# A change to a kernel

A Trainium2 kernel in raw Bass for eight cores. Each change is traced through the code before it is run; then its result is given, and at the end why.

## The inputs

From the reference program:

~~~python
D_MODEL = 1024
BATCH = 32
SEQ = 2048
DEPTH = 2
DEC_BATCH = 16
DEC_SEQ = 32
D_MIX = D_MODEL
W_A = D_MIX // 2
W_B = D_MIX - W_A
H_A = 8
DH_A = W_A // H_A
A_CHUNK = 128
CONV_K = 31
CONV_STATE = CONV_K - 1
D_IN = 3 * W_A + 3 * W_B
ALPHA = (2 * DEPTH) ** 0.25
BETA = (8 * DEPTH) ** -0.25
LN_EPS = 1e-5
def setup_inputs(seed: int = 0) -> dict:
    key = jax.random.key(seed)
    ks = jax.random.split(key, 16)
    f32 = jnp.float32
    nrm = lambda k, s: jax.random.normal(k, s, dtype=f32)
    return {
        "x_prompt": nrm(ks[0], (BATCH, SEQ, D_MODEL)),
        "x_sample": nrm(ks[1], (DEC_BATCH, DEC_SEQ, D_MODEL)),
        "cache_conv": 0.5 * nrm(ks[2], (DEPTH, DEC_BATCH, CONV_STATE, W_B)),
        "w_in": nrm(ks[3], (DEPTH, D_MODEL, D_IN)) * D_MODEL ** -0.5,
        "a_ln_g": 1.0 + 0.02 * nrm(ks[4], (DEPTH, W_A)),
        "a_ln_b": 0.02 * nrm(ks[5], (DEPTH, W_A)),
        "a_ws": nrm(ks[6], (DEPTH, H_A, A_CHUNK, A_CHUNK)) * (0.5 * A_CHUNK ** -0.5),
        "a_bias": 1.0 + 0.02 * nrm(ks[7], (DEPTH, H_A, A_CHUNK)),
        "b_conv_w": nrm(ks[8], (DEPTH, CONV_K, W_B)) * CONV_K ** -0.5,
        "b_conv_b": 0.02 * nrm(ks[9], (DEPTH, W_B)),
        "b_ln_g": 1.0 + 0.02 * nrm(ks[10], (DEPTH, W_B)),
        "b_ln_b": 0.02 * nrm(ks[11], (DEPTH, W_B)),
        "w_out": nrm(ks[12], (DEPTH, D_MIX, D_MODEL)) * (D_MIX ** -0.5 * BETA),
        "post_ln_g": 1.0 + 0.02 * nrm(ks[13], (DEPTH, D_MODEL)),
        "post_ln_b": 0.02 * nrm(ks[14], (DEPTH, D_MODEL)),
    }
~~~

## The kernel

This version passes the check below. Parts that the changes do not touch are left out, as marked.

~~~python
import contextlib
import numpy as np
import concourse.bass as bass
import concourse.mybir as mybir
from concourse.bass_utils import run_bass_kernel_spmd
F32 = mybir.dt.float32
BF16 = mybir.dt.bfloat16
I32 = mybir.dt.int32
AF = mybir.ActivationFunctionType
ALU = mybir.AluOpType
NCORES = 8
D = 1024
DEPTH = 2
SEQ = 2048
DEC_SEQ = 32
WA = 512
CONV_K = 31
HIST = 30
ALPHA = float((2 * DEPTH) ** 0.25)
LN_EPS = 1e-5
TT = 512
NBANK = 8
WBLOCKS = {"bg": 2048, "bv": 1536, "gb": 2560, "v": 512, "u": 0, "ga": 1024, "o0": 0, "o1": 512}
WNAMES = list(WBLOCKS)
class Unit:
    def __init__(self, n, layer, tile, first, last, sample, nj, pt, row0, segs, seqs):
        self.n, self.layer, self.tile = n, layer, tile
        self.first, self.last, self.sample = first, last, sample
        self.nj, self.pt, self.row0, self.segs, self.seqs = nj, pt, row0, segs, seqs
        self.T = sum(k for _, k in segs)
class Ring:
    def __init__(self, size):
        self.size, self.uses, self.at, self.emptied = size, [], {}, {"A": 0, "D": 0}
    def add(self, key, eng):
        self.emptied[eng] += 1
        self.at[key] = len(self.uses)
        self.uses.append((eng, self.emptied[eng]))
    def buf(self, key):
        return self.at[key] % self.size
    def full(self, key):
        return self.at[key] + 1
    def empty(self, key):
        return self.uses[self.at[key]][1]
    def before(self, key):
        i = self.at[key] - self.size
        return self.uses[i] if i >= 0 else None
def build_nc(n_seq=4, seq_len=SEQ, n_samp=2):
    assert seq_len % TT == 0
    nc = bass.Bass("TRN2", target_bir_lowering=False)
    dr = lambda name, shape, dt=F32, kind="ExternalInput": nc.dram_tensor(name, shape, dt, kind=kind).ap()
    tiles_per_seq = seq_len // TT
    n_tiles = n_seq * tiles_per_seq
    NS = n_samp * DEC_SEQ
    NTOK = n_tiles * TT + NS
# ... lines 55 to 77 left out
    units = []
# ... lines 79 to 86 left out
    NU = len(units)
    LU = NU // DEPTH
    J, SB, CV = [0], [0], [0]
    CH = [[0] for _ in range(4)]
    for un in units:
        J.append(J[-1] + un.nj)
        SB.append(SB[-1] + 16 * 16 * len(un.segs))
        CV.append(CV[-1] + (len(un.segs) if un.last else 0))
        for j in range(4):
            CH[j].append(CH[j][-1] + (1 if j < un.nj else 0))
    LASTS = [0]
    for un in units:
        LASTS.append(LASTS[-1] + int(un.last))
    pb = Ring(NBANK)
    def ring_out(p):
        for i in range(2 * p.nj):
            pb.add((p.n, "out", i), "D")
    for un in units:
        n = un.n
        for m in range(4):
            pb.add((n, "bg", m), "A")
        for m in range(4):
            pb.add((n, "bv", m), "D")
        if n:
            ring_out(units[n - 1])
        for m in range(4):
            pb.add((n, "conv", m), "A")
        for m in range(4):
            pb.add((n, "gb", m), "A")
        pb.add((n, "mean", 0), "A")
        pb.add((n, "sq", 0), "D")
        for j in range(un.nj):
            pb.add((n, "v", j), "A")
        for m in range(4):
            pb.add((n, "u", m), "A")
        for m in range(4):
            pb.add((n, "ga", m), "A")
        if n == 0:
            for l in range(DEPTH):
                pb.add(("bt", l), "D")
        for m in range(4):
            pb.add((n, "sgu", m), "D")
    ring_out(units[-1])
    es = contextlib.ExitStack()
    with es:
        sb = lambda name, shape, dt=F32: es.enter_context(nc.sbuf_tensor(name, shape, dt))
        sem = lambda name: es.enter_context(nc.semaphore("s_" + name))
        s_grp = sem("grp")
        s_ev = {"A": sem("ev_act"), "D": sem("ev_dve")}
        s_tril = sem("tril")
        s_cw = sem("cw")
        s_vec = sem("vec")
        s_cch = sem("cch")
        s_bt0 = sem("bt0")
        s_avb = sem("avb")
# ... lines 142 to 148 left out
        s_wmk = sem("wmk")
        s_vbb = sem("vbb")
        s_w = {b: sem("w_" + b) for b in WNAMES}
        s_xT = [sem(f"xT{i}") for i in range(2)]
# ... lines 153 to 158 left out
        s_sb = sem("sb")
# ... lines 160 to 167 left out
        s_vn = sem("vn")
# ... lines 169 to 176 left out
        s_sq = sem("sq")
# ... lines 178 to 181 left out
        W = {b: sb("w_" + b, [128, 8, 512], BF16) for b in WNAMES}
# ... lines 183 to 187 left out
        vn = sb("vn", [128, 4, WA], BF16)
        a2T = sb("a2T", [128, 4, 544], BF16)
        Sb = sb("Sb", [128, 16, 540], BF16)
        sgb = sb("sgb", [128, 4, TT])
        cT = sb("cT", [128, 4, TT])
        cbf = sb("cbf", [128, 4, TT], BF16)
        csq = sb("csq", [128, 4, TT], BF16)
# ... lines 195 to 207 left out
        sm4 = sb("sm4", [128, 4])
        Wst = sb("Wst", [128, 16, 8, 32], BF16)
        wTt = sb("wTt", [128, DEPTH, 16, 8])
        WmT = [sb(f"WmT{l}", [128, 8, 128], BF16) for l in range(DEPTH)]
        WmTs = [sb(f"WmTs{l}", [64, 2, 8, 32], BF16) for l in range(DEPTH)]
        Bt = [sb(f"Bt{l}", [128, 4, 128]) for l in range(DEPTH)]
        pg = sb("pg", [128, D])
        pbb = sb("pbb", [128, D])
        cvec = sb("cvec", [128, DEPTH, 4, 4])
        trilb = sb("trilb", [128, 128], BF16)
        i32m = sb("i32m", [128, 32])
        onesb = sb("onesb", [128, 128], BF16)
        agc, cbc, bgc, bbc = (lambda l, m: cvec[:, l, 0, m:m + 1]), (lambda l, m: cvec[:, l, 1, m:m + 1]), \
            (lambda l, m: cvec[:, l, 2, m:m + 1]), (lambda l, m: cvec[:, l, 3, m:m + 1])
        tril_f = mean_sb[:, 0:128]
        avb_f = [sgb[:, l, :] for l in range(DEPTH)]
        vbb = [vn[:, l, :] for l in range(DEPTH)]
        junk = nt_a[:].bitcast(BF16).rearrange("p (b t) -> p b t", t=TT)
        half = lambda t, h: t[:, 2 * h:2 * h + 2, :].rearrange("p m t -> p (m t)").bitcast(F32)
        tmpd = [half(cbf, 0), half(cbf, 1), half(csq, 0), half(csq, 1)]
        avg_s, avb_s = xres[1][0:NS, 0:WA], xres[1][0:NS, WA:2 * WA]
        ostage = xres[2][0:NS, 0:WA]
        banks = [es.enter_context(nc.psum_tensor(f"pb{i}", [128, 512], F32)) for i in range(NBANK)]
        bank = lambda key: banks[pb.buf(key)]
        def views(un):
            if un.sample:
                return (a2T[:, :, 0:128].rearrange("p m (s c) -> p m s c", c=64),
                        Sb[:, :, 0:120].rearrange("p g (s c) -> p g s c", c=60))
            return a2T[:, :, :].unsqueeze(2), Sb[:, :, :].unsqueeze(2)
        def xT_ready(n):
            if n < LU:
                return s_xT[n % 2], 16 * (n // 2 + 1)
            return s_xTt[n % 2], 16 * len([i for i in range(LU, n + 1) if i % 2 == n % 2])
        def pe_free(e, key):
            if pb.before(key):
                eng, c = pb.before(key)
                e.wait_ge(s_ev[eng], c)
        def pe_in_block(e, un, kind):
            x = xT[un.n % 2]
            if un.n % LU == 0:
                e.wait_ge(s_w[kind], 16 * (un.layer + 1))
            for m in range(4):
                key = (un.n, kind, m)
                pe_free(e, key)
                for k in range(8):
                    ins = e.matmul(bank(key)[:, 0:un.T], lhsT=W[kind][:, k, 128 * m:128 * m + 128], rhs=x[:, k, 0:un.T],
                                   start=(k == 0), stop=(k == 7))
                ins.then_inc(s_grp, 1)
        def pe_v(e, un):
            x = xT[un.n % 2]
            if un.n % LU == 0:
                e.wait_ge(s_w["v"], 16 * (un.layer + 1))
            for j in range(un.nj):
                key = (un.n, "v", j)
                pe_free(e, key)
                for k in range(8):
                    ins = e.matmul(bank(key)[:un.pt, :], lhsT=x[:, k, 128 * j:128 * j + un.pt], rhs=W["v"][:, k, :],
                                   start=(k == 0), stop=(k == 7))
                ins.then_inc(s_grp, 1)
        def pe_conv(e, un):
            a2v, Sv = views(un)
            if un.n % LU == 0:
                e.wait_ge(s_wst, un.layer + 1)
            e.wait_ge(s_sb, SB[un.n + 1])
            for m in range(4):
                key = (un.n, "conv", m)
                pe_free(e, key)
                for s, (c0, w) in enumerate(un.segs):
                    for mm in range(8):
                        for g in range(4):
                            ins = e.matmul(bank(key)[32 * g:32 * g + 32, c0:c0 + w], lhsT=Wst[:, 4 * m + g, mm, :],
                                           rhs=Sv[:, 4 * m + g, s, 4 * mm:4 * mm + w], start=(mm == 0), stop=(mm == 7),
                                           tile_position=(0, 32 * g))
                ins.then_inc(s_grp, 1)
        def pe_stats(e, un):
            for kind, src in [("mean", cbf), ("sq", csq)]:
                key = (un.n, kind, 0)
                pe_free(e, key)
                e.wait_ge(s_ev["A"], pb.empty((un.n, "conv", 3)))
                for m in range(4):
                    ins = e.matmul(bank(key)[:, 0:un.T], lhsT=onesb[:], rhs=src[:, m, 0:un.T], start=(m == 0), stop=(m == 3))
                ins.then_inc(s_grp, 1)
        def pe_bias(e):
            for l in range(DEPTH):
                key = ("bt", l)
                pe_free(e, key)
                e.wait_ge(s_wmk, l + 1)
                e.wait_ge(s_vbb, l + 1)
                for m in range(4):
                    for hh in range(2):
                        h = 2 * m + hh
                        ins = e.matmul(bank(key)[64 * hh:64 * hh + 64, 128 * m:128 * m + 128], lhsT=vbb[l][:, 64 * h:64 * h + 64],
                                       rhs=WmT[l][:, h, :], start=True, stop=True, tile_position=(0, 64 * hh))
                ins.then_inc(s_grp, 1)
        def pe_sgu(e, un):
            l = un.layer
            if un.sample and l == 0:
                e.wait_ge(s_wmts, 16 * 2 * DEPTH)
            e.wait_ge(s_vn, J[un.n + 1])
            for m in range(4):
                key = (un.n, "sgu", m)
                pe_free(e, key)
                if un.sample:
                    for s, (c0, w) in enumerate(un.segs):
                        for hh in range(2):
                            h = 2 * m + hh
                            ins = e.matmul(bank(key)[64 * hh:64 * hh + 64, c0:c0 + w], lhsT=vn[0:64, 0, 64 * h:64 * h + 64],
                                           rhs=WmTs[l][0:64, s, h, 0:w], start=True, stop=True, tile_position=(0, 64 * hh))
                else:
                    for j in range(un.nj):
                        for hh in range(2):
                            h = 2 * m + hh
                            ins = e.matmul(bank(key)[64 * hh:64 * hh + 64, 128 * j:128 * j + 128],
                                           lhsT=vn[:, j, 64 * h:64 * h + 64], rhs=WmT[l][:, h, :], start=True, stop=True,
                                           tile_position=(0, 64 * hh))
                ins.then_inc(s_grp, 1)
        def pe_out(e, un):
            if un.n % LU == 0:
                e.wait_ge(s_w["o0"], 16 * (un.layer + 1))
                e.wait_ge(s_w["o1"], 16 * (un.layer + 1))
            e.wait_ge(s_ya, 4 * un.n + 4)
            e.wait_ge(s_yb, 4 * un.n + 4)
            for j in range(un.nj):
                for n2 in range(2):
                    key = (un.n, "out", 2 * j + n2)
                    pe_free(e, key)
                    for k in range(8):
                        ins = e.matmul(bank(key)[:un.pt, :], lhsT=yT[:, k, 128 * j:128 * j + un.pt],
                                       rhs=W["o0" if n2 == 0 else "o1"][:, k, :], start=(k == 0), stop=(k == 7))
                    ins.then_inc(s_grp, 1)
        def pe_program(e):
            e.wait_ge(s_set, 4)
            for un in units:
                n = un.n
                e.wait_ge(*xT_ready(n))
                pe_in_block(e, un, "bg")
                pe_in_block(e, un, "bv")
                if n:
                    pe_out(e, units[n - 1])
                pe_conv(e, un)
                pe_in_block(e, un, "gb")
                pe_stats(e, un)
                pe_v(e, un)
                pe_in_block(e, un, "u")
                pe_in_block(e, un, "ga")
                if n == 0:
                    pe_bias(e)
                pe_sgu(e, un)
            pe_out(e, units[-1])
        def act_cs(e, un):
            n, l, T = un.n, un.layer, un.T
            for m in range(4):
                e.wait_ge(s_cn, 8 * n + 2 * m + 2)
                e.activation(out=cT[:, m, 0:T], in_=cT[:, m, 0:T], func=AF.Silu, scale=bgc(l, m),
                             bias=bbc(l, m)).then_inc(s_cs, 1)
        def act_out(e, un):
            n, PT = un.n, un.pt
            for j in range(un.nj):
                for n2 in range(2):
                    key = (n, "out", 2 * j + n2)
                    e.wait_ge(s_ev["D"], pb.empty(key))
                    if J[n] + j:
                        e.wait_ge(s_sq, 2 * (J[n] + j) + n2 - 1)
                    e.activation(out=junk[:PT, n2, :], in_=xres[j][:PT, 512 * n2:512 * n2 + 512], func=AF.Square,
                                 accum_out=pst[:PT, j, 1, n2:n2 + 1]).then_inc(s_sq, 1)
        def act_unit(e, un):
            n, l, T, nj, PT = un.n, un.layer, un.T, un.nj, un.pt
            for m in range(4):
                key = (n, "bg", m)
                e.wait_ge(s_grp, pb.full(key))
                if n:
                    e.wait_ge(s_um, 4 * (n - 1) + m + 1)
                e.activation(out=tmpa[m][:, 0:T], in_=bank(key)[:, 0:T], func=AF.Tanh, scale=0.5).then_inc(s_ev["A"], 1)
            if n:
                act_out(e, units[n - 1])
                e.wait_ge(s_yb, 4 * n)
                e.wait_ge(s_ya, 4 * n)
            else:
                e.wait_ge(s_vec, 16)
                e.wait_ge(s_vbb, DEPTH)
            for m in range(4):
                key = (n, "conv", m)
                e.wait_ge(s_grp, pb.full(key))
                e.activation(out=cT[:, m, 0:T], in_=bank(key)[:, 0:T], func=AF.Identity, bias=cbc(l, m), scale=1.0)
                e.activation(out=csq[:, m, 0:T], in_=bank(key)[:, 0:T], func=AF.Square, bias=cbc(l, m), scale=1.0)
                e.activation(out=cbf[:, m, 0:T], in_=bank(key)[:, 0:T], func=AF.Identity, bias=cbc(l, m),
                             scale=1.0).then_inc(s_ev["A"], 1)
            for m in range(4):
                key = (n, "gb", m)
                e.wait_ge(s_grp, pb.full(key))
                e.activation(out=sgb[:, m, 0:T], in_=bank(key)[:, 0:T], func=AF.Silu).then_inc(s_ev["A"], 1)
            key = (n, "mean", 0)
            e.wait_ge(s_grp, pb.full(key))
            if n:
                e.wait_ge(s_sq, 2 * J[n])
            e.copy(out=mean_sb[:, 0:T], in_=bank(key)[:, 0:T])
            e.activation(out=nt_a[:, 0:T], in_=bank(key)[:, 0:T], func=AF.Square).then_inc(s_ev["A"], 1)
            e.wait_ge(s_ev["D"], pb.empty((n, "bv", 3)))
            for j in range(nj):
                key = (n, "v", j)
                e.wait_ge(s_grp, pb.full(key))
                e.activation(out=tmpa[j][:PT, :], in_=bank(key)[:PT, :], func=AF.Gelu).then_inc(s_ev["A"], 1)
            for m in range(4):
                key = (n, "u", m)
                e.wait_ge(s_grp, pb.full(key))
                e.activation(out=tTt[:, m, 0:T], in_=bank(key)[:, 0:T], func=AF.Gelu).then_inc(s_ev["A"], 1)
            e.wait_ge(s_vsh, n + 1)
            if n == 0:
                e.wait_ge(s_grp, pb.full(("bt", DEPTH - 1)))
            for j in range(nj):
                e.activation(out=vn[:PT, j, :], in_=tmpa[j][:PT, :], func=AF.Identity, scale=sm1[:PT, j:j + 1],
                             bias=sm4[:PT, j:j + 1]).then_inc(s_vn, 1)
            if un.sample:
                e.wait_ge(s_xst[2], 16 * CH[2][n])
                if CH[2][min(n, LU)]:
                    e.wait_ge(s_xbst[2], 16 * CH[2][min(n, LU)])
                e.activation(out=ostage, in_=tmpa[0][:PT, :], func=AF.Identity, scale=sm1[:PT, 0:1],
                             bias=sm4[:PT, 0:1]).then_inc(s_vf, 1)
                e.wait_ge(s_vf, l + 1)
            e.wait_ge(s_vn, J[n + 1])
            for m in range(4):
                key = (n, "ga", m)
                e.wait_ge(s_grp, pb.full(key))
                e.activation(out=tmpa[m][:, 0:T], in_=bank(key)[:, 0:T], func=AF.Silu).then_inc(s_ev["A"], 1)
            act_cs(e, un)
        def act_program(e):
            for un in units:
                act_unit(e, un)
            act_out(e, units[-1])
        def dve_wst(e, l):
            e.scalar_tensor_tensor(
                out=Wst[:].rearrange("p g m c -> p (g m) c"),
                in0=wTt[:, l].rearrange("p g m -> p (g m)").unsqueeze(2).broadcast_to([128, 128, 32]), scalar=0.5,
                in1=i32m[:].unsqueeze(1).broadcast_to([128, 128, 32]), op0=ALU.mult, op1=ALU.mult).then_inc(s_wst, 1)
        def dve_prologue(e):
            e.memset(onesb[:], 1.0 / 512.0).then_inc(s_set, 1)
            e.memset(a2T[:], 0.0).then_inc(s_set, 1)
            e.memset(WmTs[0][:], 0.0).then_inc(s_set, 1)
            e.memset(WmTs[1][:], 0.0).then_inc(s_set, 1)
            e.wait_ge(s_cw, 16 * 2)
            dve_wst(e, 0)
            e.wait_ge(s_tril, 16)
            e.tensor_copy(out=trilb[:], in_=tril_f).then_inc(s_trb, 1)
        def dve_bias_operands(e):
            e.wait_ge(s_trb, 1)
            e.wait_ge(s_avb, 16 * DEPTH)
            for l in range(DEPTH):
                e.tensor_copy(out=vbb[l], in_=avb_f[l]).then_inc(s_vbb, 1)
            e.wait_ge(s_wm, 16 * DEPTH)
            for l in range(DEPTH):
                e.tensor_tensor(out=WmT[l][:], in0=WmT[l][:], in1=trilb[:].unsqueeze(1).broadcast_to([128, 8, 128]),
                                op=ALU.mult).then_inc(s_wmk, 1)
        def dve_bias(e):
            for l in range(DEPTH):
                key = ("bt", l)
                e.wait_ge(s_bt0, 16 * 2 * DEPTH)
                e.wait_ge(s_grp, pb.full(key))
                e.tensor_tensor(out=Bt[l][:], in0=bank(key)[:, :].rearrange("p (m q) -> p m q", q=128), in1=Bt[l][:],
                                op=ALU.add).then_inc(s_ev["D"], 1)
            e.wait_ge(s_ev["D"], pb.empty(("bt", DEPTH - 1)))
        def dve_yb(e, un):
            n, T = un.n, un.T
            for m in range(4):
                e.wait_ge(s_cs, 4 * n + m + 1)
                e.tensor_tensor(out=yT[:, 4 + m, 0:T], in0=cT[:, m, 0:T], in1=sgb[:, m, 0:T], op=ALU.mult).then_inc(s_yb, 1)
        def dve_norm(e, un, j):
            n, PT = un.n, un.pt
            xr = xres[j]
            e.wait_ge(s_ps, J[n] + j + 1)
            e.scalar_tensor_tensor(out=xr[:PT, :], in0=xr[:PT, :], scalar=psc[:PT, j, 0:1], in1=pg[:PT, :],
                                   op0=ALU.subtract, op1=ALU.mult).then_inc(s_wb, 1)
            e.wait_ge(s_wb, J[n] + j + 1)
            e.scalar_tensor_tensor(out=xr[:PT, :], in0=xr[:PT, :], scalar=prs[:PT, j:j + 1], in1=pbb[:PT, :],
                                   op0=ALU.mult, op1=ALU.add).then_inc(s_xo, 1)
        def dve_out(e, un):
            n, PT = un.n, un.pt
            for j in range(un.nj):
                for n2 in range(2):
                    key = (n, "out", 2 * j + n2)
                    e.wait_ge(s_grp, pb.full(key))
                    if n2 == 0:
                        e.wait_ge(s_xload[j], 16 * CH[j][n + 1])
                    e.scalar_tensor_tensor(out=xres[j][:PT, 512 * n2:512 * n2 + 512], in0=xres[j][:PT, 512 * n2:512 * n2 + 512],
                                           scalar=ALPHA, in1=bank(key)[:PT, :], op0=ALU.mult, op1=ALU.add,
                                           accum_out=pst[:PT, j, 0, n2:n2 + 1]).then_inc(s_ev["D"], 1)
                if j == 0 and n % LU == 0:
                    e.wait_ge(s_pg, 16 * 2 * (un.layer + 1))
                if j:
                    dve_norm(e, un, j - 1)
            dve_norm(e, un, un.nj - 1)
            if un.sample:
                l = un.layer
                e.wait_ge(s_avl, 16 * 2 * (l + 1))
                e.wait_ge(s_vf, l + 1)
                e.tensor_tensor(out=ostage, in0=ostage, in1=avg_s, op=ALU.mult).then_inc(s_vfd, 1)
                e.wait_ge(s_vfd, 2 * l + 1)
                e.tensor_tensor(out=ostage, in0=ostage, in1=avb_s, op=ALU.add).then_inc(s_vfd, 1)
        def dve_bv(e, un):
            n, segs = un.n, un.segs
            a2v, Sv = views(un)
            e.wait_ge(s_hist, n + 1)
            if un.last and CV[n]:
                e.wait_ge(s_ocs, 16 * CV[n])
            for m in range(4):
                key = (n, "bv", m)
                e.wait_ge(s_ev["A"], pb.empty((n, "bg", m)))
                e.wait_ge(s_grp, pb.full(key))
                for s, (c0, w) in enumerate(segs):
                    ins = e.scalar_tensor_tensor(out=a2v[:, m, s, HIST:HIST + w], in0=tmpa[m][:, c0:c0 + w], scalar=1.0,
                                                 in1=bank(key)[:, c0:c0 + w], op0=ALU.add, op1=ALU.mult)
                if un.last:
                    for s, (c0, w) in enumerate(segs):
                        ins = e.scalar_tensor_tensor(out=alast[:, m, s, :], in0=tmpa[m][:, c0 + w - 32:c0 + w], scalar=1.0,
                                                     in1=bank(key)[:, c0 + w - 32:c0 + w], op0=ALU.add, op1=ALU.mult)
                ins.then_inc(s_ev["D"], 1)
        def dve_rstd(e, un):
            n, T = un.n, un.T
            key = (n, "sq", 0)
            e.wait_ge(s_ev["A"], pb.empty((n, "mean", 0)))
            e.wait_ge(s_grp, pb.full(key))
            e.scalar_tensor_tensor(out=nt_a[:, 0:T], in0=bank(key)[:, 0:T], scalar=LN_EPS, in1=nt_a[:, 0:T],
                                   op0=ALU.add, op1=ALU.subtract).then_inc(s_ev["D"], 1)
            x, y = nt_a[:, 0:T], rstd_b[:, 0:T]
            ta, xh = tmpd[0][:, 0:T], tmpd[2][:, 0:T]
            r0 = 9 * n
            e.wait_ge(s_ev["D"], pb.empty(key))
            e.tensor_scalar(out=y.bitcast(I32), in0=x.bitcast(I32), scalar1=1, scalar2=None,
                            op0=ALU.arith_shift_right).then_inc(s_rs, 1)
            e.wait_ge(s_rs, r0 + 1)
            e.tensor_scalar(out=y.bitcast(I32), in0=y.bitcast(I32), scalar1=-1, scalar2=0x5f3759df, op0=ALU.mult,
                            op1=ALU.add).then_inc(s_rs, 1)
            e.tensor_scalar(out=xh, in0=x, scalar1=-0.5, scalar2=None, op0=ALU.mult).then_inc(s_rs, 1)
            for it in range(2):
                e.wait_ge(s_rs, r0 + 3 * it + 3)
                e.tensor_tensor(out=ta, in0=y, in1=y, op=ALU.mult).then_inc(s_rs, 1)
                e.wait_ge(s_rs, r0 + 3 * it + 4)
                e.tensor_tensor(out=ta, in0=ta, in1=xh, op=ALU.mult).then_inc(s_rs, 1)
                e.wait_ge(s_rs, r0 + 3 * it + 5)
                e.scalar_tensor_tensor(out=y, in0=ta, scalar=1.5, in1=y, op0=ALU.add, op1=ALU.mult).then_inc(s_rs, 1)
        def dve_vstats(e, un):
            n, nj, PT = un.n, un.nj, un.pt
            for j in range(nj):
                e.wait_ge(s_ev["A"], pb.empty((n, "v", j)))
                e.bn_stats(out=st6v[:PT, j, :], in_=tmpa[j][:PT, :]).then_inc(s_bn, 1)
                e.wait_ge(s_bn, J[n] + j + 1)
                e.bn_aggr(out=mv[:PT, j, :], in_=st6v[:PT, j, :]).then_inc(s_mv, 1)
            e.wait_ge(s_vrs, n + 1)
            e.wait_ge(s_mv, J[n + 1])
            e.scalar_tensor_tensor(out=sm4[:PT, 0:nj], in0=mv[:PT, 0:nj, 0], scalar=-1.0, in1=sm1[:PT, 0:nj],
                                   op0=ALU.mult, op1=ALU.mult).then_inc(s_vsh, 1)
        def dve_cnorm(e, un):
            n, T = un.n, un.T
            e.wait_ge(s_rs, 9 * n + 9)
            for m in range(4):
                e.tensor_tensor(out=cT[:, m, 0:T], in0=cT[:, m, 0:T], in1=mean_sb[:, 0:T], op=ALU.subtract).then_inc(s_cn, 1)
                e.wait_ge(s_cn, 8 * n + 2 * m + 1)
                e.tensor_tensor(out=cT[:, m, 0:T], in0=cT[:, m, 0:T], in1=rstd_b[:, 0:T], op=ALU.mult).then_inc(s_cn, 1)
        def dve_sgu(e, un):
            n, l, T = un.n, un.layer, un.T
            lc = un.segs[0][1] if un.sample else 128
            for m in range(4):
                key = (n, "sgu", m)
                e.wait_ge(s_grp, pb.full(key))
                e.scalar_tensor_tensor(
                    out=tmpd[m][:, 0:T].rearrange("p (c q) -> p c q", q=lc),
                    in0=bank(key)[:, 0:T].rearrange("p (c q) -> p c q", q=lc), scalar=agc(l, m),
                    in1=Bt[l][:, m, 0:lc].unsqueeze(1).broadcast_to([128, T // lc, lc]), op0=ALU.mult,
                    op1=ALU.add).then_inc(s_ev["D"], 1)
        def dve_program(e):
            dve_prologue(e)
            for un in units:
                n = un.n
                if n == LU:
                    e.wait_ge(s_grp, pb.full((n - 1, "conv", 3)))
                    dve_wst(e, 1)
                dve_bv(e, un)
                if n == 0:
                    dve_bias_operands(e)
                if n:
                    dve_out(e, units[n - 1])
                dve_rstd(e, un)
                dve_vstats(e, un)
                dve_cnorm(e, un)
                if n == 0:
                    dve_bias(e)
                dve_sgu(e, un)
                dve_yb(e, un)
            dve_out(e, units[-1])
        def pool_weight(e, l, b):
            if l:
                last = {"o0": ("out", 2 * units[LU - 1].nj - 2), "o1": ("out", 2 * units[LU - 1].nj - 1),
                        "v": ("v", units[LU - 1].nj - 1)}.get(b, (b, 3))
                e.wait_ge(s_grp, pb.full((LU - 1,) + last))
            e.dma_start(out=W[b][:], in_=wb[l, WNAMES.index(b)]).then_inc(s_w[b], 16)
        def pool_xT(e, n):
            un = units[n]
            if n >= 2:
                e.wait_ge(s_grp, pb.full((n - 2, "ga", 3)))
            src = xsT if un.sample else xpT[un.tile]
            e.dma_start(out=xT[n % 2][:, :, 0:un.T], in_=src).then_inc(s_xT[n % 2], 16)
        def pool_hist(e, un):
            n = un.n
            a2v, Sv = views(un)
            if n:
                e.wait_ge(s_sb, SB[n])
            else:
                e.wait_ge(s_set, 4)
            if un.sample:
                e.wait_ge(s_cch, 16)
                e.tensor_scalar(out=a2v[:, :, :, 0:HIST], in0=chs[:, un.layer], scalar1=2.0, scalar2=None,
                                op0=ALU.mult).then_inc(s_hist, 1)
            elif un.first:
                e.memset(a2T[:, :, 0:HIST], 0.0).then_inc(s_hist, 1)
            else:
                e.tensor_copy(out=a2T[:, :, 0:HIST], in_=a2T[:, :, TT:TT + HIST]).then_inc(s_hist, 1)
        def pool_out(e, un):
            n, PT = un.n, un.pt
            for j in range(un.nj):
                c0 = 5 * (J[n] + j)
                e.wait_ge(s_ev["D"], pb.empty((n, "out", 2 * j + 1)))
                e.wait_ge(s_sq, 2 * (J[n] + j) + 2)
                e.tensor_tensor(out=psc[:PT, j, 0:2], in0=pst[:PT, j, :, 0], in1=pst[:PT, j, :, 1], op=ALU.add).then_inc(s_pc, 1)
                e.wait_ge(s_pc, c0 + 1)
                e.tensor_scalar(out=psc[:PT, j, 0:2], in0=psc[:PT, j, 0:2], scalar1=1.0 / D, scalar2=None,
# ... lines 632 to 635 left out
                e.tensor_scalar(out=psc[:PT, j, 3:4], in0=psc[:PT, j, 1:2], scalar1=LN_EPS, scalar2=None,
                                op0=ALU.add).then_inc(s_pc, 1)
                e.wait_ge(s_pc, c0 + 4)
                e.tensor_tensor(out=psc[:PT, j, 3:4], in0=psc[:PT, j, 3:4], in1=psc[:PT, j, 2:3],
# ... lines 640 to 647 left out
        def pool_vrstd(e, un):
            n, nj, PT = un.n, un.nj, un.pt
            e.wait_ge(s_mv, J[n + 1])
            if n:
                e.wait_ge(s_vn, J[n])
                if units[n - 1].sample:
                    e.wait_ge(s_vf, units[n - 1].layer + 1)
            e.tensor_scalar(out=sm0[:PT, 0:nj], in0=mv[:PT, 0:nj, 1], scalar1=LN_EPS, scalar2=None,
                            op0=ALU.add).then_inc(s_veps, 1)
            e.wait_ge(s_veps, n + 1)
            e.tensor_tensor(out=sm1[:PT, 0:nj], in0=sm0[:PT, 0:nj], in1=mhalf[:PT, 0:nj], op=ALU.pow).then_inc(s_vrs, 1)
        def pool_ya(e, un):
            n, T = un.n, un.T
            for m in range(4):
                e.wait_ge(s_ev["A"], pb.empty((n, "ga", m)))
                e.tensor_tensor(out=tTt[:, m, 0:T], in0=tTt[:, m, 0:T], in1=tmpa[m][:, 0:T], op=ALU.mult).then_inc(s_um, 1)
            for m in range(4):
                e.wait_ge(s_ev["D"], pb.empty((n, "sgu", m)))
                e.wait_ge(s_um, 4 * n + m + 1)
                e.tensor_tensor(out=yT[:, m, 0:T], in0=tmpd[m][:, 0:T], in1=tTt[:, m, 0:T], op=ALU.mult).then_inc(s_ya, 1)
        def pool_program(e):
            pool_weight(e, 0, "bg")
            pool_xT(e, 0)
            pool_weight(e, 0, "bv")
            e.memset(mhalf[:], -0.5).then_inc(s_mh, 1)
            pool_hist(e, units[0])
            pool_weight(e, 0, "gb")
            for l in range(DEPTH):
                e.dma_start(out=WmT[l][:], in_=a_wsT[l]).then_inc(s_wm, 16)
            for b in ["v", "u", "ga", "o0", "o1"]:
                pool_weight(e, 0, b)
            e.wait_ge(s_mh, 1)
            for un in units:
                n = un.n
                if n + 1 < LU:
                    pool_xT(e, n + 1)
                if n == LU - 1:
                    pool_weight(e, 1, "bg")
                    pool_weight(e, 1, "bv")
                if n:
                    pool_out(e, units[n - 1])
                if n + 1 < NU:
                    if un.last:
                        e.wait_ge(s_ev["D"], pb.empty((n, "bv", 3)))
                        ns = len(un.segs)
                        e.tensor_scalar(out=alast[:, :, 0:ns, :], in0=alast[:, :, 0:ns, :], scalar1=0.5, scalar2=None,
                                        op0=ALU.mult).then_inc(s_al, 1)
                    pool_hist(e, units[n + 1])
                elif un.last:
                    e.wait_ge(s_ev["D"], pb.empty((n, "bv", 3)))
                    e.tensor_scalar(out=alast[:, :, 0:1, :], in0=alast[:, :, 0:1, :], scalar1=0.5, scalar2=None,
                                    op0=ALU.mult).then_inc(s_al, 1)
                if n == LU - 1:
                    pool_weight(e, 1, "gb")
                if n == LU:
                    pool_weight(e, 1, "o0")
                    pool_weight(e, 1, "o1")
                pool_vrstd(e, un)
                if n == LU - 1:
                    pool_weight(e, 1, "v")
                    pool_weight(e, 1, "u")
                    pool_weight(e, 1, "ga")
                pool_ya(e, un)
            pool_out(e, units[-1])
        def sp_prologue(e):
# ... lines 713 to 716 left out
            for l in range(DEPTH):
                e.dma_start(out=avb_f[l], in_=a_ln_b[l].partition_broadcast(128)).then_inc(s_avb, 16)
            for l in range(DEPTH):
                for hh in range(2):
# ... lines 721 to 724 left out
        def sp_params(e, l):
            e.dma_start(out=pg[:], in_=post_ln_g[l].partition_broadcast(128)).then_inc(s_pg, 16)
            e.dma_start(out=pbb[:], in_=post_ln_b[l].partition_broadcast(128)).then_inc(s_pg, 16)
        def sp_xT(e, n):
            un, src = units[n], units[n - LU]
            e.wait_ge(s_grp, pb.full((n - 2, "ga", 3)))
            for j in range(src.nj):
                e.wait_ge(s_xbst[j], 16 * CH[j][src.n + 1])
            e.dma_start_transpose(out=xT[n % 2][:, :, 0:un.T], in_=x1b[un.row0:un.row0 + un.T, :]).then_inc(s_xTt[n % 2], 16)
        def sp_shuffle(e, un):
            n, segs = un.n, un.segs
            a2v, Sv = views(un)
            ncol = segs[0][1] + 28
            e.wait_ge(s_ev["D"], pb.empty((n, "bv", 3)))
            if n:
                e.wait_ge(s_grp, pb.full((n - 1, "conv", 3)))
            for s in range(4):
                for q in range(4):
                    for sg in range(len(segs)):
                        e.dma_start(out=Sv[32 * s:32 * s + 32, :, sg, 0:ncol].rearrange("p (m f) c -> p m f c", f=4)[:, :, q, :],
                                    in_=a2v[32 * q:32 * q + 32, :, sg, s:s + ncol]).then_inc(s_sb, 16)
        def sp_store(e, un):
            n, PT = un.n, un.pt
# ... lines 748 to 757 left out
            if un.sample:
                e.wait_ge(s_vfd, 2 * un.layer + 2)
                e.dma_start(out=nav[un.layer], in_=ostage).then_inc(s_ovs, 16)
        def sp_xload(e, un):
            n, PT = un.n, un.pt
            for j in range(un.nj):
# ... lines 764 to 767 left out
                if n and units[n - 1].sample:
                    e.wait_ge(s_ovs, 16 * (units[n - 1].layer + 1))
                if un.layer == 0:
                    src = xs if un.sample else xp[r:r + PT, :]
# ... lines 772 to 775 left out
            if un.sample:
                if CH[1][n]:
                    e.wait_ge(s_xst[1], 16 * CH[1][n])
                    e.wait_ge(s_xbst[1], 16 * CH[1][min(n, LU)])
                e.dma_start(out=avg_s, in_=a_ln_g[un.layer].partition_broadcast(NS)).then_inc(s_avl, 16)
                e.dma_start(out=avb_s, in_=a_ln_b[un.layer].partition_broadcast(NS)).then_inc(s_avl, 16)
        def sp_program(e):
            sp_prologue(e)
# ... lines 784 to 813 left out
                def _(e):
                    pe_program(e)
                @block.scalar
                def _(e):
                    act_program(e)
                @block.vector
                def _(e):
                    dve_program(e)
                @block.gpsimd
                def _(e):
                    pool_program(e)
                @block.sync
                def _(e):
                    sp_program(e)
    return nc
_CONSTS = None
def _consts():
    global _CONSTS
    if _CONSTS is None:
        k = np.arange(128)
        _CONSTS = {
            "c_tril": (k[:, None] <= k[None, :]).astype(np.float32),
            "c_i32": (k[:, None] % 32 == np.arange(32)[None, :]).astype(np.float32),
        }
    return _CONSTS
_NC_CACHE = {}
def kernel(x_prompt, x_sample, cache_conv, w_in, a_ln_g, a_ln_b, a_ws, a_bias, b_conv_w, b_conv_b,
# ... lines 841 to 859 left out
    key = (n_seq, seq_len, n_samp)
    if key not in _NC_CACHE:
# ... lines 862 to 876 left out
    R = res.results
# ... lines 878 to 886 left out
~~~

## The check

Each version is built for the chip and then run in the instruction-level simulator with its race detector on. The run must end, and the outputs must be finite and agree with the reference within bounds. A version can fail by a data race, a semaphore race, a deadlock, NaN or inf, wrong values, a read of memory that it has not written, or a refusal by the build. The simulator fills memory that was never written with NaN and refuses most reads of bytes that still belong to an earlier tile.

## Change 1, to the kernel above

~~~diff
--- before.py
+++ after.py
@@ -107,23 +107,29 @@
             pb.add((n, "bg", m), "A")
         for m in range(4):
             pb.add((n, "bv", m), "D")
+        for m in range(4):
+            pb.add((n, "gb", m), "A")
         if n:
             ring_out(units[n - 1])
-        for m in range(4):
-            pb.add((n, "conv", m), "A")
-        for m in range(4):
-            pb.add((n, "gb", m), "A")
-        pb.add((n, "mean", 0), "A")
-        pb.add((n, "sq", 0), "D")
+            for m in range(4):
+                pb.add((n, "conv", m), "A")
         for j in range(un.nj):
             pb.add((n, "v", j), "A")
+        if n:
+            pb.add((n, "mean", 0), "A")
+            pb.add((n, "sq", 0), "D")
         for m in range(4):
             pb.add((n, "u", m), "A")
+        if n == 0:
+            for l in range(DEPTH):
+                pb.add(("bt", l), "D")
         for m in range(4):
             pb.add((n, "ga", m), "A")
         if n == 0:
-            for l in range(DEPTH):
-                pb.add(("bt", l), "D")
+            for m in range(4):
+                pb.add((n, "conv", m), "A")
+            pb.add((n, "mean", 0), "A")
+            pb.add((n, "sq", 0), "D")
         for m in range(4):
             pb.add((n, "sgu", m), "D")
     ring_out(units[-1])
@@ -220,8 +226,8 @@
         agc, cbc, bgc, bbc = (lambda l, m: cvec[:, l, 0, m:m + 1]), (lambda l, m: cvec[:, l, 1, m:m + 1]), \
             (lambda l, m: cvec[:, l, 2, m:m + 1]), (lambda l, m: cvec[:, l, 3, m:m + 1])
         tril_f = mean_sb[:, 0:128]
-        avb_f = [sgb[:, l, :] for l in range(DEPTH)]
-        vbb = [vn[:, l, :] for l in range(DEPTH)]
+        avb_f = [cT[:, l, :] for l in range(DEPTH)]
+        vbb = [csq[:, l, :] for l in range(DEPTH)]
         junk = nt_a[:].bitcast(BF16).rearrange("p (b t) -> p b t", t=TT)
         half = lambda t, h: t[:, 2 * h:2 * h + 2, :].rearrange("p m t -> p (m t)").bitcast(F32)
         tmpd = [half(cbf, 0), half(cbf, 1), half(csq, 0), half(csq, 1)]
@@ -342,16 +348,21 @@
                 e.wait_ge(*xT_ready(n))
                 pe_in_block(e, un, "bg")
                 pe_in_block(e, un, "bv")
+                pe_in_block(e, un, "gb")
                 if n:
                     pe_out(e, units[n - 1])
-                pe_conv(e, un)
-                pe_in_block(e, un, "gb")
-                pe_stats(e, un)
-                pe_v(e, un)
-                pe_in_block(e, un, "u")
-                pe_in_block(e, un, "ga")
-                if n == 0:
+                    pe_conv(e, un)
+                    pe_v(e, un)
+                    pe_stats(e, un)
+                    pe_in_block(e, un, "u")
+                    pe_in_block(e, un, "ga")
+                else:
+                    pe_v(e, un)
+                    pe_in_block(e, un, "u")
                     pe_bias(e)
+                    pe_in_block(e, un, "ga")
+                    pe_conv(e, un)
+                    pe_stats(e, un)
                 pe_sgu(e, un)
             pe_out(e, units[-1])
         def act_cs(e, un):
@@ -370,21 +381,29 @@
                         e.wait_ge(s_sq, 2 * (J[n] + j) + n2 - 1)
                     e.activation(out=junk[:PT, n2, :], in_=xres[j][:PT, 512 * n2:512 * n2 + 512], func=AF.Square,
                                  accum_out=pst[:PT, j, 1, n2:n2 + 1]).then_inc(s_sq, 1)
-        def act_unit(e, un):
-            n, l, T, nj, PT = un.n, un.layer, un.T, un.nj, un.pt
+        def act_bg(e, un):
+            n, T = un.n, un.T
             for m in range(4):
                 key = (n, "bg", m)
                 e.wait_ge(s_grp, pb.full(key))
                 if n:
                     e.wait_ge(s_um, 4 * (n - 1) + m + 1)
                 e.activation(out=tmpa[m][:, 0:T], in_=bank(key)[:, 0:T], func=AF.Tanh, scale=0.5).then_inc(s_ev["A"], 1)
+        def act_gb(e, un):
+            n, T = un.n, un.T
             if n:
-                act_out(e, units[n - 1])
                 e.wait_ge(s_yb, 4 * n)
+            for m in range(4):
+                key = (n, "gb", m)
+                e.wait_ge(s_grp, pb.full(key))
+                e.activation(out=sgb[:, m, 0:T], in_=bank(key)[:, 0:T], func=AF.Silu).then_inc(s_ev["A"], 1)
+        def act_conv(e, un):
+            n, l, T = un.n, un.layer, un.T
+            if n:
                 e.wait_ge(s_ya, 4 * n)
             else:
                 e.wait_ge(s_vec, 16)
-                e.wait_ge(s_vbb, DEPTH)
+                e.wait_ge(s_grp, pb.full(("bt", DEPTH - 1)))
             for m in range(4):
                 key = (n, "conv", m)
                 e.wait_ge(s_grp, pb.full(key))
@@ -392,29 +411,31 @@
                 e.activation(out=csq[:, m, 0:T], in_=bank(key)[:, 0:T], func=AF.Square, bias=cbc(l, m), scale=1.0)
                 e.activation(out=cbf[:, m, 0:T], in_=bank(key)[:, 0:T], func=AF.Identity, bias=cbc(l, m),
                              scale=1.0).then_inc(s_ev["A"], 1)
-            for m in range(4):
-                key = (n, "gb", m)
-                e.wait_ge(s_grp, pb.full(key))
-                e.activation(out=sgb[:, m, 0:T], in_=bank(key)[:, 0:T], func=AF.Silu).then_inc(s_ev["A"], 1)
+        def act_mean(e, un):
+            n, T = un.n, un.T
             key = (n, "mean", 0)
             e.wait_ge(s_grp, pb.full(key))
             if n:
                 e.wait_ge(s_sq, 2 * J[n])
             e.copy(out=mean_sb[:, 0:T], in_=bank(key)[:, 0:T])
             e.activation(out=nt_a[:, 0:T], in_=bank(key)[:, 0:T], func=AF.Square).then_inc(s_ev["A"], 1)
+        def act_v(e, un):
+            n, PT = un.n, un.pt
             e.wait_ge(s_ev["D"], pb.empty((n, "bv", 3)))
-            for j in range(nj):
+            for j in range(un.nj):
                 key = (n, "v", j)
                 e.wait_ge(s_grp, pb.full(key))
                 e.activation(out=tmpa[j][:PT, :], in_=bank(key)[:PT, :], func=AF.Gelu).then_inc(s_ev["A"], 1)
+        def act_u(e, un):
+            n, T = un.n, un.T
             for m in range(4):
                 key = (n, "u", m)
                 e.wait_ge(s_grp, pb.full(key))
                 e.activation(out=tTt[:, m, 0:T], in_=bank(key)[:, 0:T], func=AF.Gelu).then_inc(s_ev["A"], 1)
+        def act_vn(e, un):
+            n, l, PT = un.n, un.layer, un.pt
             e.wait_ge(s_vsh, n + 1)
-            if n == 0:
-                e.wait_ge(s_grp, pb.full(("bt", DEPTH - 1)))
-            for j in range(nj):
+            for j in range(un.nj):
                 e.activation(out=vn[:PT, j, :], in_=tmpa[j][:PT, :], func=AF.Identity, scale=sm1[:PT, j:j + 1],
                              bias=sm4[:PT, j:j + 1]).then_inc(s_vn, 1)
             if un.sample:
@@ -424,11 +445,32 @@
                 e.activation(out=ostage, in_=tmpa[0][:PT, :], func=AF.Identity, scale=sm1[:PT, 0:1],
                              bias=sm4[:PT, 0:1]).then_inc(s_vf, 1)
                 e.wait_ge(s_vf, l + 1)
+        def act_ga(e, un):
+            n, T = un.n, un.T
             e.wait_ge(s_vn, J[n + 1])
             for m in range(4):
                 key = (n, "ga", m)
                 e.wait_ge(s_grp, pb.full(key))
                 e.activation(out=tmpa[m][:, 0:T], in_=bank(key)[:, 0:T], func=AF.Silu).then_inc(s_ev["A"], 1)
+        def act_unit(e, un):
+            n = un.n
+            act_bg(e, un)
+            act_gb(e, un)
+            if n:
+                act_out(e, units[n - 1])
+                act_conv(e, un)
+                act_v(e, un)
+                act_mean(e, un)
+                act_u(e, un)
+                act_vn(e, un)
+                act_ga(e, un)
+            else:
+                act_v(e, un)
+                act_u(e, un)
+                act_vn(e, un)
+                act_ga(e, un)
+                act_conv(e, un)
+                act_mean(e, un)
             act_cs(e, un)
         def act_program(e):
             for un in units:
@@ -544,13 +586,15 @@
                 e.tensor_tensor(out=ta, in0=ta, in1=xh, op=ALU.mult).then_inc(s_rs, 1)
                 e.wait_ge(s_rs, r0 + 3 * it + 5)
                 e.scalar_tensor_tensor(out=y, in0=ta, scalar=1.5, in1=y, op0=ALU.add, op1=ALU.mult).then_inc(s_rs, 1)
-        def dve_vstats(e, un):
+        def dve_vbn(e, un):
             n, nj, PT = un.n, un.nj, un.pt
             for j in range(nj):
                 e.wait_ge(s_ev["A"], pb.empty((n, "v", j)))
                 e.bn_stats(out=st6v[:PT, j, :], in_=tmpa[j][:PT, :]).then_inc(s_bn, 1)
                 e.wait_ge(s_bn, J[n] + j + 1)
                 e.bn_aggr(out=mv[:PT, j, :], in_=st6v[:PT, j, :]).then_inc(s_mv, 1)
+        def dve_vshift(e, un):
+            n, nj, PT = un.n, un.nj, un.pt
             e.wait_ge(s_vrs, n + 1)
             e.wait_ge(s_mv, J[n + 1])
             e.scalar_tensor_tensor(out=sm4[:PT, 0:nj], in0=mv[:PT, 0:nj, 0], scalar=-1.0, in1=sm1[:PT, 0:nj],
@@ -581,15 +625,18 @@
                     e.wait_ge(s_grp, pb.full((n - 1, "conv", 3)))
                     dve_wst(e, 1)
                 dve_bv(e, un)
-                if n == 0:
-                    dve_bias_operands(e)
                 if n:
                     dve_out(e, units[n - 1])
-                dve_rstd(e, un)
-                dve_vstats(e, un)
+                    dve_vbn(e, un)
+                    dve_rstd(e, un)
+                    dve_vshift(e, un)
+                else:
+                    dve_bias_operands(e)
+                    dve_vbn(e, un)
+                    dve_vshift(e, un)
+                    dve_bias(e)
+                    dve_rstd(e, un)
                 dve_cnorm(e, un)
-                if n == 0:
-                    dve_bias(e)
                 dve_sgu(e, un)
                 dve_yb(e, un)
             dve_out(e, units[-1])
@@ -666,21 +713,26 @@
                 e.wait_ge(s_um, 4 * n + m + 1)
                 e.tensor_tensor(out=yT[:, m, 0:T], in0=tmpd[m][:, 0:T], in1=tTt[:, m, 0:T], op=ALU.mult).then_inc(s_ya, 1)
         def pool_program(e):
+            pool_xT(e, 0)
             pool_weight(e, 0, "bg")
-            pool_xT(e, 0)
             pool_weight(e, 0, "bv")
             e.memset(mhalf[:], -0.5).then_inc(s_mh, 1)
             pool_hist(e, units[0])
             pool_weight(e, 0, "gb")
             for l in range(DEPTH):
                 e.dma_start(out=WmT[l][:], in_=a_wsT[l]).then_inc(s_wm, 16)
-            for b in ["v", "u", "ga", "o0", "o1"]:
+            for b in ["v", "u", "ga"]:
                 pool_weight(e, 0, b)
             e.wait_ge(s_mh, 1)
             for un in units:
                 n = un.n
+                if n == 0:
+                    e.wait_ge(s_sb, SB[1])
                 if n + 1 < LU:
                     pool_xT(e, n + 1)
+                if n == 0:
+                    pool_weight(e, 0, "o0")
+                    pool_weight(e, 0, "o1")
                 if n == LU - 1:
                     pool_weight(e, 1, "bg")
                     pool_weight(e, 1, "bv")
~~~

### Trace

1. The hunks, in order.
- Ring: `gb` moves ahead of `ring_out`. For n>0 the order is conv, v, mean/sq, u, ga, sgu. For n=0 it is v, u, bt, ga, conv, mean/sq, sgu.
- Aliases: `avb_f` moves from `sgb` to `cT`, and `vbb` moves from `vn` to `csq`.
- `pe_program`: reordered, with a separate branch for n=0.
- ACT: `act_unit` is split into helpers and reordered. The `s_yb` wait goes to `act_gb` and the `s_ya` wait to `act_conv`. The bt wait goes from the vn block to `act_conv`, replacing `s_vbb`.
- DVE: `dve_vstats` is split into `dve_vbn` and `dve_vshift`. For n=0 `dve_bias` runs before `dve_rstd`.
- Pool: `pool_xT(e, 0)` goes first. A wait on `SB[1]` is added, and `o0`/`o1` load after it.

2. Does each engine evict in ring order, as `s_ev` counts need?
- A, n=0: the ring gives bg, gb, v, u, ga, conv, mean. ACT runs bg, gb, v, u, vn (no `s_ev`), ga, conv, mean.
- A, n>0: the ring gives bg, gb, conv, v, mean, u, ga. ACT matches, since `act_out` and `act_vn` raise only `s_sq`, `s_vn` and `s_vf`.
- D, n=0: bv, bt, sq, sgu. DVE runs bv, bias, rstd, sgu.
- D, n>0: bv, out(n-1), sq, sgu. DVE runs bv, out, vbn, rstd, vshift, cnorm, sgu.
- PE issues in the same order as the ring in both branches, so `full(key)` is right too.

3. Banks for n=0: bg 0-3, bv 4-7, gb 0-3, v 4-7, u 0-3, bt 4-5, ga 6,7,0,1, conv 2-5, mean 6, sq 7, sgu 0-3. That is 36 uses.
- Question: does a bank wait close a cycle? conv2 and conv3 need bt0 and bt1 freed by DVE, and `dve_bias` follows `dve_vshift`.
- vshift needs `s_vrs`; Pool needs `s_mv`; `dve_vbn` needs the v evictions. None needs conv.
- mean in bank 6 needs ga0, whose ACT read follows `act_vn`, and that needs only `s_vsh`. The chain is acyclic.

4. Banks for n=1, starting at use 36: bg 4-7, bv 0-3, gb 4-7, out 0-7, conv 0-3, v 4-7, mean 0, sq 1, u 2-5, ga 6,7,0,1, sgu 2-5.
- out4 needs gb0 evicted. `act_gb` now precedes `act_out`, so it does not wait for out.
- ga3 needs sq freed. `dve_rstd` waits `pb.empty((n, "mean", 0))`, and ACT runs mean before u and vn.
- vshift comes after rstd, and `act_vn` waits for it only after mean and u. The next unit's bg takes banks 6,7,0,1 behind ga. A one-tile sample shortens out and v but keeps the same engine orders, so the dependencies do not reverse.

5. Does the n=0 bias block wait on something later? `pe_bias` needs `s_wmk` and `s_vbb`, both from `dve_bias_operands`, which stands before `dve_vbn`. Its inputs are DMA loads, and WmT is issued on Pool before the v weight. Pool's new `e.wait_ge(s_sb, SB[1])` needs shuffle(0), which needs bv(0). That needs xT 0, bg and bv weights and hist(0), all issued earlier on Pool. `pool_hist(units[1])` has the same wait before `pool_vrstd`, so only xT 1, `o0` and `o1` become newly delayed. SP's exact order is left out; the printed `sp_shuffle` waits for none of these.

6. Is the `SB[1]` count exact? Unit 1's shuffle increments `s_sb` only after bv(1), which needs hist(1), which Pool does after this wait. PE's n=0 wait in `pe_conv` now comes later, but `sp_shuffle` for n=1 waits `pb.full((n - 1, "conv", 3))`. No increment of unit 1 can meet either wait.

7. The `avb_f` alias: `cT[:, l, :]` is [128, 512] fp32, as the `sgb` slice was. The printed DMA writes through `avb_f[l]`, and DVE reads after `s_avb` reaches 32. Can `act_conv` overwrite cT too early? It waits for bt1 in `s_grp`; PE waited `s_vbb` = 2 for bt1, and DVE raised that on completing its copies. The removed direct wait is covered transitively. `act_gb` at n=0 writes `sgb`, which no longer stages anything.

8. The `vbb` alias: `csq[:, l, :]` is [128, 512] bf16. csq rows 0 and 1 are also `tmpd[2]`.
- DVE writes them, PE reads them for bt, then `act_conv` writes csq after bt1.
- `dve_rstd` uses `tmpd[2]` only after sq is full, hence after PE has read csq and cbf.
- `act_vn` lost its bt wait, but `vn` no longer holds the bias operand.

9. `tril_f` in `mean_sb`: DVE waits `s_trb` before raising `s_vbb`. `act_mean` follows `act_conv`'s bt wait, which covers that read. `cvec` is first needed by conv bias, after `s_vec`. DVE's `agc` read follows the ACT mean eviction through `dve_rstd`.

10. Later-unit overwrites.
- `act_gb` waits `s_yb` = 4n before replacing `sgb`, and that same wait precedes the cT write in `act_conv`.
- `act_conv` waits `s_ya` = 4n before cbf/csq, protecting Pool's `tmpd` reads. `act_u` comes later, so `tTt` is free too.
- `act_v` overwrites tmpa only after bv3. `act_vn` follows all bn reads through `s_vsh`, and `act_ga` waits `s_vn`.
- Moving vbn before rstd leaves mv safe: the previous vshift waited on Pool's `s_vrs`, which follows Pool's mv read.
- `mean_sb` is rewritten only after ACT's previous `act_cs` waited for all eight `s_cn` increments of that unit.
- `nt_a` is rewritten after `s_sq`, and act_out's junk write there follows previous out evictions, hence the earlier rstd.

11. Weights and x. All xT readers (bg, bv, gb, v, u, ga) still end at ga3, which `pool_xT` and `sp_xT` test. For layer 1, PE reaches gb(LU) before out(LU-1). Pool issues the gb load in iteration LU-1, waiting gb3 of LU-1, not out. `o0`/`o1` load in iteration LU after their out groups, and those groups follow gb(LU) without needing the new weights. No cycle results.

12. Bias values: `dve_bias` still ends with `pb.empty(("bt", DEPTH - 1))`, before rstd and sgu, so Bt is complete at its first read. The Trainium skill's PSUM page says a start flag clears bits over a bank's written quadrants, not data; bt and sgu groups are single start/stop matmuls, so nothing accumulated is lost. conv and stats keep their own accumulation loops unchanged.

13. No printed line yields a fault. The riskiest new access is ACT's n=0 write of cT and csq over the staged bias operands, closed by `e.wait_ge(s_grp, pb.full(("bt", DEPTH - 1)))`. The residual risk is in the left-out SP program. The forecast is a pass.

Verdict before the run: it passes the check (chance of passing: 90 in 100).

### Result

The version passed the check. It also gave the right result on a Trainium2 chip.

## Why change 1 passed

A near version failed with a data race:

~~~text
RaceCondition: Single-core race (core 0)
WRITE(sgb) without proper synchronization with prior op READ(sgb) which is DVE instruction #11, but this WRITE is only synchronized with DVE instructions through #4.
Prior Instruction I-19768 : DVE TensorCopy out=[dt.bfloat16@csq_set:[[2048, 128], [1, 512]]] in=[dt.float32@sgb_set:[[2048, 128], [1, 512]]]  update:S[s_vbb]++1
Current Instruction I-16235 : ACT Activation out=[dt.float32@sgb_set:[[2048, 128], [1, 512]]] in=[dt.float32@pb0_set:[[512, 128], [1, 512]], 0, 1, 0] func=ActivationFunctionType.Silu  update:S[s_ev_act]++1
~~~

From that version to this one:

~~~diff
--- before.py
+++ after.py
@@ -227,5 +227,5 @@
             (lambda l, m: cvec[:, l, 2, m:m + 1]), (lambda l, m: cvec[:, l, 3, m:m + 1])
         tril_f = mean_sb[:, 0:128]
-        avb_f = [sgb[:, l, :] for l in range(DEPTH)]
+        avb_f = [cT[:, l, :] for l in range(DEPTH)]
         vbb = [csq[:, l, :] for l in range(DEPTH)]
         junk = nt_a[:].bitcast(BF16).rearrange("p (b t) -> p b t", t=TT)
~~~

The place most easily broken is unit 0's staging of the bias operands. `act_gb` now runs before conv, and at `n == 0` it waits only for `s_grp` before writing `sgb`. Before the change, the `e.wait_ge(s_vbb, DEPTH)` in `act_unit`, ahead of its conv loop, came earlier on ACT than the gb evictions, so `sgb` could hold `avb_f`.

The new line `avb_f = [cT[:, l, :] for l in range(DEPTH)]` moves the staging to a buffer that ACT first writes in `act_conv`. That write follows `e.wait_ge(s_grp, pb.full(("bt", DEPTH - 1)))`. PE reaches that count only after `e.wait_ge(s_vbb, l + 1)` for both layers, so DVE has already read `cT`. PE has also read `vbb` in `csq` by then.

The near version kept `avb_f` in `sgb`. Its message pairs the DVE TensorCopy `sgb` to `csq` with an ACT Silu write of `sgb` from `pb0`, the bank of gb 0. Counted in the code, DVE #11 is likely the first `vbb` copy: four memsets, `dve_wst`, the `trilb` copy and four bv operations precede it. "Through #4" fits the four memsets behind PE's `e.wait_ge(s_set, 4)`.

The rule comes from the message and the code: the overwriting engine needs a wait chain from the reader.

The trace in hindsight. The forecast was right. Step 7 decided it: `act_gb` writes `sgb`, "which no longer stages anything", and the bt wait transitively covers the `cT` overwrite. The near version's race confirms that hazard.

One side statement in step 5 is false: "Its inputs are DMA loads". The `avb_f` and `WmT` operands are loaded by DMA, but `trilb` is written by DVE's `tensor_copy` in `dve_prologue` and waited for through `s_trb`. The acyclic conclusion stands.

The 36 uses of unit 0 and the banks of units 0 and 1 recount correctly. Steps 5 and 13 left the SP order open, since `sp_program` is partly left out. The simulator pass settles that for the simulated run, and the chip result is reported separately as right.

To carry over. When an eviction is moved ahead of a step that carried a wait, check every buffer it writes for startup data staged there under another name, and find the wait chain from that data's last reader to the new first write.
